# Spatial-gating products moved from the projection PSUM ring to the transpose ring and interleaved with the first half of the gate projection

A Trainium2 kernel in raw Bass, reviewed for correctness before it was run.

## The reference

~~~python
import functools
import jax, jax.numpy as jnp
from jax import lax
import numpy as np
D_MODEL = 1024
BATCH = 1
SEQ = 512
DEPTH = 1
DEC_BATCH = 8
DEC_SEQ = 8
PAST_LEN = 2048
PAGE_SIZE = 128
A_GROUPS = ((128, 1), (512, 4), (2048, 16))
A_N_GROUPS = 3
A_HEADS = 8
A_HEAD_DIM = 64
A_WIDTH = A_HEADS * A_HEAD_DIM
A_STEPS = 128
A_BLOCK = 128
B_CHUNK = 128
B_GROUPS = 8
B_WIDTH = D_MODEL
B_GROUP_DIM = B_WIDTH // B_GROUPS
MOE_GROUPS = 4
MOE_EXPERTS_PER_GROUP = 4
MOE_EXPERTS = MOE_GROUPS * MOE_EXPERTS_PER_GROUP
MOE_TOP_K = 2
MOE_HIDDEN = 512
EPS = 1e-6
IN_COLS = 3 * A_N_GROUPS * A_WIDTH + 2 * B_WIDTH + 2 * D_MODEL
kernel_name = 'hybrid_dilated_attn_sgu_hmoe_step'
def alibi_slopes():
    n = A_N_GROUPS * A_HEADS
    e = jnp.arange(1, n + 1, dtype=jnp.float32)
    return jnp.exp2(-8.0 * e / n).reshape(A_N_GROUPS, A_HEADS)
def adaln(c, w, b, n):
    mod = jax.nn.silu(c) @ w + b
    return jnp.split(mod, n, axis=-1)
def rmsnorm_mod(x, gain, shift, scale):
    xf = x.astype(jnp.float32)
    y = xf * lax.rsqrt(jnp.mean(jnp.square(xf), axis=-1, keepdims=True) + EPS)
    y = y * gain.astype(jnp.float32) * (1.0 + scale[:, None, :].astype(jnp.float32)) + shift[:, None, :].astype(jnp.float32)
    return y.astype(x.dtype)
def layernorm(x, g, b):
    xf = x.astype(jnp.float32)
    mu = jnp.mean(xf, axis=-1, keepdims=True)
    var = jnp.mean(jnp.square(xf - mu), axis=-1, keepdims=True)
    return ((xf - mu) * lax.rsqrt(var + EPS) * g.astype(jnp.float32) + b.astype(jnp.float32)).astype(x.dtype)
def in_projection(h, w_in):
    z = h @ w_in
    b, s, _ = z.shape
    n_qkv = 3 * A_N_GROUPS * A_WIDTH
    qkv = z[..., :n_qkv].reshape(b, s, 3, A_N_GROUPS, A_HEADS, A_HEAD_DIM)
    o = n_qkv
    u = jax.nn.gelu(z[..., o:o + B_WIDTH])
    v = jax.nn.gelu(z[..., o + B_WIDTH:o + 2 * B_WIDTH])
    o = o + 2 * B_WIDTH
    ga = jax.nn.sigmoid(z[..., o:o + D_MODEL])
    gb = jax.nn.sigmoid(z[..., o + D_MODEL:o + 2 * D_MODEL])
    return qkv, u, v, ga, gb
def dilated_attn_prompt(q, k, v, dil, slopes):
    b, s, h, dh = q.shape
    n_steps = s // dil
    nb = -(-n_steps // A_BLOCK)
    pad = nb * A_BLOCK - n_steps
    def to_blocks(t):
        t = t.reshape(b, n_steps, dil, h, dh)
        t = jnp.pad(t, ((0, 0), (0, pad), (0, 0), (0, 0), (0, 0)))
        return t.reshape(b, nb, A_BLOCK, dil, h, dh)
    def with_prev(t):
        prev = jnp.pad(t[:, :-1], ((0, 0), (1, 0), (0, 0), (0, 0), (0, 0), (0, 0)))
        return jnp.concatenate([prev, t], axis=2)
    qb = to_blocks(q)
    kc = with_prev(to_blocks(k))
    vc = with_prev(to_blocks(v))
    scores = jnp.einsum('bnqrhd,bnkrhd->bnrhqk', qb, kc, preferred_element_type=jnp.float32) * (dh ** -0.5)
    qi = jnp.arange(A_BLOCK)[:, None]
    ki = jnp.arange(2 * A_BLOCK)[None, :]
    delta = qi + A_BLOCK - ki
    band = (delta >= 0) & (delta <= A_STEPS)
    has_prev = (jnp.arange(nb) > 0)[:, None, None] | (ki >= A_BLOCK)[None]
    valid = band[None] & has_prev
    dist = (delta * dil).astype(jnp.float32)
    scores = scores - slopes[:, None, None] * dist[None]
    scores = jnp.where(valid[None, :, None, None], scores, -jnp.inf)
    m = jnp.max(scores, axis=-1, keepdims=True)
    p = jnp.exp(scores - m)
    den = jnp.sum(p, axis=-1)
    o = jnp.einsum('bnrhqk,bnkrhd->bnqrhd', p, vc.astype(jnp.float32))
    den = jnp.transpose(den, (0, 1, 4, 2, 3))
    lse = jnp.transpose(m[..., 0], (0, 1, 4, 2, 3)) + jnp.log(den)
    o = o / den[..., None]
    o = o.reshape(b, nb * A_BLOCK, dil, h, dh)[:, :n_steps].reshape(b, s, h, dh)
    lse = lse.reshape(b, nb * A_BLOCK, dil, h)[:, :n_steps].reshape(b, s, h)
    return o, lse
def dilated_attn_sample(q, k_new, v_new, k_buf, v_buf, dil, slopes):
    buf, t, dh = k_buf.shape[1], q.shape[1], q.shape[-1]
    kc = jnp.concatenate([k_buf, k_new.astype(k_buf.dtype)], axis=1)
    vc = jnp.concatenate([v_buf, v_new.astype(v_buf.dtype)], axis=1)
    j = jnp.arange(A_STEPS + 1)
    idx = buf + jnp.arange(t)[:, None] - dil * j[None, :]
    valid = idx >= 0
    idx = jnp.maximum(idx, 0)
    kg = kc[:, idx]
    vg = vc[:, idx]
    scores = jnp.einsum('bthd,btjhd->bhtj', q, kg, preferred_element_type=jnp.float32) * (dh ** -0.5)
    scores = scores - slopes[:, None, None] * (dil * j).astype(jnp.float32)[None, None, :]
    scores = jnp.where(valid[None, None], scores, -jnp.inf)
    m = jnp.max(scores, axis=-1, keepdims=True)
    p = jnp.exp(scores - m)
    den = jnp.sum(p, axis=-1)
    o = jnp.einsum('bhtj,btjhd->bthd', p, vg.astype(jnp.float32)) / jnp.transpose(den, (0, 2, 1))[..., None]
    lse = jnp.transpose(m[..., 0] + jnp.log(den), (0, 2, 1))
    return o, lse
def combine_groups(outs, lses):
    w = jax.nn.softmax(jnp.stack(lses, axis=0), axis=0)
    return jnp.sum(w[..., None] * jnp.stack(outs, axis=0), axis=0)
def mixer_a_prompt(qkv, slopes):
    outs, lses, new_kv = [], [], []
    for g, (win, dil) in enumerate(A_GROUPS):
        q, k, v = qkv[:, :, 0, g], qkv[:, :, 1, g], qkv[:, :, 2, g]
        o, lse = dilated_attn_prompt(q, k, v, dil, slopes[g])
        outs.append(o)
        lses.append(lse)
        keep = min(win, q.shape[1])
        new_kv.append(jnp.stack([k[:, -keep:], v[:, -keep:]], axis=2))
    return combine_groups(outs, lses), new_kv
def mixer_a_sample(qkv, caches, slopes):
    outs, lses, new_kv = [], [], []
    for g, (win, dil) in enumerate(A_GROUPS):
        q, k, v = qkv[:, :, 0, g], qkv[:, :, 1, g], qkv[:, :, 2, g]
        kv_buf = caches[g]
        o, lse = dilated_attn_sample(q, k, v, kv_buf[:, :, 0], kv_buf[:, :, 1], dil, slopes[g])
        outs.append(o)
        lses.append(lse)
        new_kv.append(jnp.stack([k, v], axis=2))
    return combine_groups(outs, lses), new_kv
def spatial_gating(u, v, w_s, b_s):
    b, s, _ = v.shape
    cl = min(s, B_CHUNK)
    vb = v.reshape(b, s // cl, cl, B_GROUPS, B_GROUP_DIM)
    w = jnp.where(jnp.tril(jnp.ones((cl, cl), dtype=bool)), w_s[:, :cl, :cl], 0.0)
    mixed = jnp.einsum('gts,bnsgc->bntgc', w, vb) + jnp.transpose(b_s[:, :cl])[None, None, :, :, None]
    return u * mixed.reshape(b, s, B_WIDTH).astype(u.dtype)
def hier_moe(h, w_rg, b_rg, w_re, b_re, w_gate, w_up, w_down):
    b, s, d = h.shape
    x = h.reshape(b * s, d)
    g_logits = (x @ w_rg + b_rg).astype(jnp.float32)
    g_prob, g_idx = lax.top_k(jax.nn.softmax(g_logits, axis=-1), 1)
    e_logits = (jnp.einsum('nd,gde->nge', x, w_re) + b_re).astype(jnp.float32)
    e_logits = jnp.take_along_axis(e_logits, g_idx[:, :, None], axis=1)[:, 0]
    e_top, e_idx = lax.top_k(e_logits, MOE_TOP_K)
    weights = jax.nn.softmax(e_top, axis=-1) * g_prob
    expert = g_idx * MOE_EXPERTS_PER_GROUP + e_idx
    combine = jnp.einsum('nk,nke->ne', weights, jax.nn.one_hot(expert, MOE_EXPERTS, dtype=jnp.float32))
    hg = jnp.einsum('nd,edf->nef', x, w_gate)
    hu = jnp.einsum('nd,edf->nef', x, w_up)
    act = (jax.nn.silu(hg) * hu).astype(jnp.float32) * combine[:, :, None]
    y = jnp.einsum('nef,efd->nd', act.astype(x.dtype), w_down)
    return y.reshape(b, s, d)
def decoder_layer(x, c, attend, w_ada, b_ada, norm1_g, norm2_g, w_in, sgu_ln_g, sgu_ln_b, sgu_w, sgu_b,
                  w_pa, w_pb, w_o, w_rg, b_rg, w_re, b_re, w_gate, w_up, w_down):
    sh1, sc1, gt1, sh2, sc2, gt2 = adaln(c, w_ada, b_ada, 6)
    h = rmsnorm_mod(x, norm1_g, sh1, sc1)
    qkv, u, v, ga, gb = in_projection(h, w_in)
    o_a, new_kv = attend(qkv)
    vn = layernorm(v, sgu_ln_g, sgu_ln_b)
    o_b = spatial_gating(u, vn, sgu_w, sgu_b)
    b, s = x.shape[:2]
    pa = o_a.reshape(b, s, A_WIDTH).astype(x.dtype) @ w_pa
    pb = o_b @ w_pb
    x = x + gt1[:, None, :] * ((ga * pa + gb * pb) @ w_o)
    h = rmsnorm_mod(x, norm2_g, sh2, sc2)
    x = x + gt2[:, None, :] * hier_moe(h, w_rg, b_rg, w_re, b_re, w_gate, w_up, w_down)
    return x, new_kv, vn
def setup_inputs(seed: int = 0) -> dict:
    key = jax.random.key(seed)
    ks = iter(jax.random.split(key, 40))
    def nrm(shape, scale):
        return jax.random.normal(next(ks), shape, jnp.float32) * scale
    L, D = DEPTH, D_MODEL
    x_prompt = nrm((BATCH, SEQ, D), 1.0)
    x_sample = nrm((DEC_BATCH, DEC_SEQ, D), 1.0)
    cache_kv_w128 = nrm((L, DEC_BATCH, min(A_GROUPS[0][0], PAST_LEN), 2, A_HEADS, A_HEAD_DIM), 1.0)
    cache_kv_w512 = nrm((L, DEC_BATCH, min(A_GROUPS[1][0], PAST_LEN), 2, A_HEADS, A_HEAD_DIM), 1.0)
    cache_kv_w2048 = nrm((L, DEC_BATCH, min(A_GROUPS[2][0], PAST_LEN), 2, A_HEADS, A_HEAD_DIM), 1.0)
    c_prompt = nrm((BATCH, D), 1.0)
    c_sample = nrm((DEC_BATCH, D), 1.0)
    return {
        'x_prompt': x_prompt,
        'x_sample': x_sample,
        'cache_kv_w128': cache_kv_w128,
        'cache_kv_w512': cache_kv_w512,
        'cache_kv_w2048': cache_kv_w2048,
        'c_prompt': c_prompt,
        'c_sample': c_sample,
        'w_ada': nrm((L, D, 6 * D), 0.5 * D ** -0.5),
        'b_ada': nrm((L, 6 * D), 0.02),
        'norm1_g': 1.0 + nrm((L, D), 0.05),
        'norm2_g': 1.0 + nrm((L, D), 0.05),
        'w_in': nrm((L, D, IN_COLS), D ** -0.5),
        'sgu_ln_g': 1.0 + nrm((L, B_WIDTH), 0.05),
        'sgu_ln_b': nrm((L, B_WIDTH), 0.02),
        'sgu_w': jnp.tril(nrm((L, B_GROUPS, B_CHUNK, B_CHUNK), B_CHUNK ** -0.5)),
        'sgu_b': 1.0 + nrm((L, B_GROUPS, B_CHUNK), 0.1),
        'w_pa': nrm((L, A_WIDTH, D), A_WIDTH ** -0.5),
        'w_pb': nrm((L, B_WIDTH, D), B_WIDTH ** -0.5),
        'w_o': nrm((L, D, D), D ** -0.5),
        'w_route_group': nrm((L, D, MOE_GROUPS), D ** -0.5),
        'b_route_group': nrm((L, MOE_GROUPS), 0.01),
        'w_route_expert': nrm((L, MOE_GROUPS, D, MOE_EXPERTS_PER_GROUP), D ** -0.5),
        'b_route_expert': nrm((L, MOE_GROUPS, MOE_EXPERTS_PER_GROUP), 0.01),
        'w_gate': nrm((L, MOE_EXPERTS, D, MOE_HIDDEN), D ** -0.5),
        'w_up': nrm((L, MOE_EXPERTS, D, MOE_HIDDEN), D ** -0.5),
        'w_down': nrm((L, MOE_EXPERTS, MOE_HIDDEN, D), MOE_HIDDEN ** -0.5),
        'normf_g': 1.0 + nrm((D,), 0.05),
        'w_ada_final': nrm((D, 2 * D), 0.5 * D ** -0.5),
        'b_ada_final': nrm((2 * D,), 0.02),
    }
def reference(x_prompt, x_sample, cache_kv_w128, cache_kv_w512, cache_kv_w2048, c_prompt, c_sample,
              w_ada, b_ada, norm1_g, norm2_g, w_in, sgu_ln_g, sgu_ln_b, sgu_w, sgu_b, w_pa, w_pb, w_o,
              w_route_group, b_route_group, w_route_expert, b_route_expert, w_gate, w_up, w_down,
              normf_g, w_ada_final, b_ada_final):
    slopes = alibi_slopes()
    hp, hs = x_prompt, x_sample
    kv_p = ([], [], [])
    kv_s = ([], [], [])
    v_s = []
    for l in range(DEPTH):
        lw = (w_ada[l], b_ada[l], norm1_g[l], norm2_g[l], w_in[l], sgu_ln_g[l], sgu_ln_b[l], sgu_w[l], sgu_b[l],
              w_pa[l], w_pb[l], w_o[l], w_route_group[l], b_route_group[l], w_route_expert[l], b_route_expert[l],
              w_gate[l], w_up[l], w_down[l])
        attend_p = functools.partial(mixer_a_prompt, slopes=slopes)
        hp, new_p, _ = decoder_layer(hp, c_prompt, attend_p, *lw)
        attend_s = functools.partial(mixer_a_sample,
                                     caches=(cache_kv_w128[l], cache_kv_w512[l], cache_kv_w2048[l]),
                                     slopes=slopes)
        hs, new_s, vn_s = decoder_layer(hs, c_sample, attend_s, *lw)
        for g in range(A_N_GROUPS):
            kv_p[g].append(new_p[g])
            kv_s[g].append(new_s[g])
        v_s.append(vn_s)
    shp, scp = adaln(c_prompt, w_ada_final, b_ada_final, 2)
    y_prompt = rmsnorm_mod(hp, normf_g, shp, scp)
    shs, scs = adaln(c_sample, w_ada_final, b_ada_final, 2)
    y_sample = rmsnorm_mod(hs, normf_g, shs, scs)
    new_kv_w128_prompt = jnp.stack(kv_p[0], axis=0)
    new_kv_w512_prompt = jnp.stack(kv_p[1], axis=0)
    new_kv_w2048_prompt = jnp.stack(kv_p[2], axis=0)
    new_kv_w128_sample = jnp.stack(kv_s[0], axis=0)
    new_kv_w512_sample = jnp.stack(kv_s[1], axis=0)
    new_kv_w2048_sample = jnp.stack(kv_s[2], axis=0)
    new_sgu_v_sample = jnp.stack(v_s, axis=0)
    return (y_prompt, y_sample, new_kv_w128_prompt, new_kv_w512_prompt, new_kv_w2048_prompt,
            new_kv_w128_sample, new_kv_w512_sample, new_kv_w2048_sample, new_sgu_v_sample)
_drawn_inputs = setup_inputs
def setup_inputs(seed=0):
    import zlib
    import numpy as np
    out = dict(_drawn_inputs(seed))
    spreads = {}
    factors = {'cache_kv_w128': 5.943,
     'cache_kv_w512': 2.905,
     'norm2_g': 3.394,
     'sgu_ln_b': 2.753,
     'sgu_b': 4.274,
     'b_route_group': 8.0,
     'b_route_expert': 8.0,
     'cache_kv_w2048': 4.329}
    for name, (base, spread) in spreads.items():
        noise = np.random.default_rng([zlib.crc32(name.encode()), seed]).standard_normal(out[name].shape)
        drawn = base * np.exp(spread * noise) if base else spread * noise
        out[name] = __import__('jax').numpy.asarray(drawn.astype(out[name].dtype))
    for name, factor in factors.items():
        out[name] = (out[name] * factor).astype(out[name].dtype)
    return out
~~~

## The kernel before

This version passed the check below.

Parts that the change does not touch are left out, as marked.

~~~python
from contextlib import ExitStack
import numpy as np
import concourse.bass as bass
from concourse import mybir
F32 = mybir.dt.float32
F32R = mybir.dt.float32r
U32 = mybir.dt.uint32
ALU = mybir.AluOpType
ACT = mybir.ActivationFunctionType
AX = mybir.AxisListType
P = 128
D = 1024
KD = D // P
SEQ, NB, NT = 512, 8, 8
NS = NB * NT
TILES = 5
ROWS = [P] * 4 + [NS]
TOK = SEQ + NS
H, DH = 8, 64
AW = H * DH
DILS = (1, 4, 16)
WINS = (128, 512, 2048)
STEPS = 128
CH = 512
E_ALL, FF = 16, 512
CAP = 128
EROWS = 640
EPS = 1e-6
NEG = -1e30
SLOTS = 4
SLOT = 4096
HALF = SLOT // 2
NC_CLS = (1, 4, 8)
CLS0 = (0, 1, 5)
XT = 13
KEYS = STEPS + NT
KT_SLOTS = 10
QUADS = ((0, 1), (1, 5), (5, 9), (9, 13))
WORK = 14936
OW = AW + 16
def head_of(hp):
    return 2 * (hp % 4) + hp // 4
CST = {}
# ... lines 44 to 51 left out
CONST_W = const_layout()
# ... lines 53 to 162 left out
def build(nc, t, out):
    ctx = ExitStack()
    with ctx:
        def sem(name):
            return ctx.enter_context(nc.semaphore(name))
        def dram(name, shape, dt=F32):
            return nc.dram_tensor(name, shape, dt, kind="Internal").ap()
# ... lines 170 to 176 left out
        arena = ctx.enter_context(nc.sbuf_tensor("arena", [P, STAT0 + 672], F32))
        cst = ctx.enter_context(nc.sbuf_tensor("cst", [P, CONST_W], F32))
        kept, stat = arena[:, KEPT0:STAT0], arena[:, STAT0:STAT0 + 672]
        psum = ctx.enter_context(nc.psum_tensor("psum", [P, 8, CH], F32))
# ... lines 181 to 243 left out
        KT = at(MIX0, KT_SLOTS, 4, KEYS)
# ... lines 245 to 295 left out
        MOE_SLOTS = 6
# ... lines 297 to 306 left out
        LAST_BANKS = ((0, 1), (2, 3), (4, 7), (5, 6), (0, 1))
# ... lines 308 to 317 left out
        KV_OUTS = [4, 4 + 10, 4 + 10 + 10]
# ... lines 319 to 357 left out
            "x2_done", "y_zero", "y_zeroed", "spread_done", "y_gathered", "y_gated"))
        pool_turn = sem("pool_turn")
        x1_in, x1_done, h2_done, rt_in, rt_exp_in, rt_exp, mask_done, rows_done, zero_out, tok_out = (
            sem(n) for n in ("x1_in", "x1_done", "h2_done", "rt_in", "rt_exp_in", "rt_exp", "mask_done", "rows_done",
                             "zero_out", "tok_out"))
        vn_scaled = sem("vn_scaled")
        mix_hi, mix_lo = sem("mix_hi"), sem("mix_lo")
        sgub_in, ob_hi, ob_lo = sem("sgub_in"), sem("ob_hi"), sem("ob_lo")
        sq2, var2, sqrt2 = sem("sq2"), sem("var2"), sem("sqrt2")
        h2_out, wrt_zero, shift_in = sem("h2_out"), sem("wrt_zero"), sem("shift_in")
        z_done, sqa = pair("z_done"), sem("sqa")
        lgT_filled, lgT_out, before_done = sem("lgT_filled"), sem("lgT_out"), sem("before_done")
        hot_done, hot_filled, slot_ready = sem("hot_done"), sem("hot_filled"), sem("slot_ready")
        kv_out, abias_in, scored, exped, oin_in, lse_dif, lse_exp, oc_done = (
            sem(n) for n in ("kv_out", "abias_in", "scored", "exped",
                             "oin_in", "lse_dif", "lse_exp", "oc_done"))
        mm = Ring([psum[:, b, :] for b in range(5)], mm_filled, mm_act, mm_dve)
        ada_bank = psum[:, 5, :]
        tp = Ring([psum[:, b, :] for b in (6, 7, 5)], tp_filled, tp_act, tp_dve)
        tp.rotate((0, 1))
        tp.stage("c", 2, "dve")
        tp.stage("h", 2 * TILES, "act")
        tp.stage("mod", 1, "dve")
        mm.stage("v", 2 * TILES, "act")
        tp.stage("sgu", 3, "dve")
        tp.stage("rep", 1, "dve")
        mm.stage("u", 2 * TILES, "act")
        mm.stage("sgu", H, "dve")
        mm.stage("sgu4", 2, "dve")
        tp.stage("ob4", 2, "act")
        mm.stage("gb", 2 * TILES, "act")
        mm.stage("pb", 2 * TILES, "dve")
        GT = [(g, i, [i - 1, i] if g == 0 and i else [i]) for g in range(3) for i in range(4)]
        for g in range(3):
            if g == 0:
                mm.stage("q0", TILES, "act")
            mm.stage(f"k{g}", TILES, "dve")
            mm.stage(f"w{g}", TILES, "act")
            tp.stage(f"qk{g}", 1 + TILES, "act")
            for i in range(6):
                if i < 4:
                    mm.stage(f"s{g}{i}", 2 * len(GT[4 * g + i][2]), "dve")
                if i == 5 and g < 2:
                    mm.stage(f"q{g + 1}", TILES, "act")
                if i >= 2:
                    tp.stage(f"p{g}{i - 2}", 2 * len(GT[4 * g + i - 2][2]), "act")
                    mm.stage(f"o{g}{i - 2}", 1, "dve")
        PT_AT = 11
        KT_USER = ["act", "dve"] * 6 + ["act"]
        tp.rotate((0, 1, 2))
        for b in range(NB + 2):
            if b < NB:
                for x in range(XT):
                    if b and x == PT_AT:
                        tp.stage(f"pt{b - 1}", 1, "dve")
                    tp.stage(f"kt{b}x{x}", 1, KT_USER[x])
# ... lines 414 to 426 left out
        THIRD_LAST = max(m for m, used in enumerate(tp.at) if used == 2)
# ... lines 428 to 430 left out
        Z_ORDER = [z for i in range(TILES + 2) for z in ([(i, 0)] if i < TILES else []) + ([(i - 2, 1)] if i >= 2 else [])]
# ... lines 432 to 445 left out
        ADA_COLS = 4 * CH
        ada = [(w_ada, t["b_ada"][0], G) for G in range(3)] + [(w_adaf, t["b_ada_final"], 0)]
        QKV = 3 * 3 * AW
# ... lines 449 to 451 left out
        def put(name, last, *srcs):
# ... lines 453 to 455 left out
            split.extend([False] * len(srcs))
        def put_chunks(name, last, w, js, between=None):
            for j, pair_ in zip(js, last):
                for m, h in zip(pair_, halves(w, j)):
# ... lines 460 to 467 left out
        def tile_order(name, j):
            return (4, 0, 1, 2, 3) if paired(name, j) else (0, 1, 2, 3, 4)
        def bank_of(name, j, i):
            return mm.first[name] + TILES * j + tile_order(name, j).index(i)
        def projected(name, n=1):
# ... lines 473 to 507 left out
        N_SLOTS = len(stream)
# ... lines 509 to 513 left out
        LEADS = [(name, j, half) for name in sorted(S0, key=lambda a: S0[a][0]) for j in range(len(S0[name]) // 2)
# ... lines 515 to 523 left out
        PAIRS = E_ALL // 2
# ... lines 525 to 531 left out
        def wait_slot_read(eng, n):
            last = slot_last[n]
            if isinstance(last, tuple):
                eng.wait_ge(ada_read if last[0] == "ada" else tp_filled, last[1] + 1)
            else:
                eng.wait_ge(mm_filled, last + 1)
        def wait_samples_read(eng, n):
            if n in lead_of:
# ... lines 540 to 542 left out
                else:
                    mm.wait_filled(eng, bank_of(name, j, 4))
        def wait_keys_read(eng, n):
            b, x = divmod(n, XT)
            quad = [x < x1_ for _, x1_ in QUADS].index(True)
            if quad == 3:
                eng.wait_ge(mm_filled, mm.first[f"ss{b}"] + 1)
            else:
                eng.wait_ge(kt_read, 3 * b + quad + 1)
# ... lines 552 to 566 left out
        def _(sp):
# ... lines 568 to 606 left out
            GATE_READ, UP_READ, DOWN_READ = (gate_read, gate_filled), (up_read, up_filled), (y0_filled, y1_filled)
# ... lines 608 to 624 left out
        def _(pool):
# ... lines 626 to 730 left out
            pool.dma_start(mixc, mixd).then_inc(mix_back, 16)
            pool.dma_start(mix[0:NS, 4, :], mixd4).then_inc(mix_back, 16)
            load_modulation(pool, 0)
            mm.wait_emptied(pool, mm.first["pa"] + 9)
# ... lines 735 to 800 left out
        def _(pe):
# ... lines 802 to 804 left out
            def transposes(first, u, n, pieces):
                tp.wait_empty(pe, first + u)
                bank = tp.bank(first + u)
                for k, a in enumerate(pieces):
                    ins = nc.tensor.transpose(bank[0:a.shape[-1], k * n:k * n + a.shape[0]], a,
                                              c_("ident", a.shape[0])[:, 0:a.shape[0]])
                ins.then_inc(tp_filled, 1)
            def half_wait(n):
                pe.wait_ge(lo_done, halves_to[n])
# ... lines 814 to 820 left out
            def ada_step(G, k):
# ... lines 822 to 829 left out
                ins.then_inc(ada_read, 1)
            def project(name, lhs, j, g=0, ada_from=None, ahead=(None, None), at_=(1, 1), between=None):
                for half in range(2):
                    tiles = range(4) if paired(name, j) else range(TILES)
# ... lines 834 to 841 left out
            def samples_product(name, j, lhs, half):
# ... lines 843 to 848 left out
                for k in range(4):
                    for out_, cols in quarters(m):
                        ins = nc.tensor.matmul(out_, lhs[:, 4 * half + k, :], raw[:, k, cols],
                                               start=(half == 0 and k == 0), stop=(half == 1 and k == 3))
                ins.then_inc(samples_read if half == 0 else mm_filled, 1)
            def half_product(name, lhs, j, g, half, i):
                n = S0[name][2 * j + half]
# ... lines 856 to 879 left out
            def turn_rows(rows):
# ... lines 881 to 883 left out
                for q in range(4):
                    ins = nc.tensor.transpose(tp.bank(m)[:, q * P:(q + 1) * P], rows[:, q * P:(q + 1) * P], c_("ident"))
                ins.then_inc(tp_filled, 1)
            pe.wait_ge(const_in, 16)
            pe.wait_ge(silu_done, 1)
# ... lines 889 to 901 left out
            H_PARTS = (hT, hT_lo)
            def first_rows(n):
                half_wait(n)
                _, w_hi, w_lo = half_slot(n)
                for i in range(4):
                    mm.wait_empty(pe, bank_of("v", 0, i))
                for k in range(4):
                    pe.wait_ge(h_lo, k + 1)
                    for i in range(4):
                        rows = slice(i * P, (i + 1) * P)
                        three_passes(mm.bank(bank_of("v", 0, i)), hT[:, k, rows], hT_lo[:, k, rows], w_hi[:, k, :],
                                     w_lo[:, k, :], k == 0, False)
            first_rows(S0["v"][0])
            pe.wait_ge(h4_lo_set, 1)
            half_product("v", H_PARTS, 0, 0, 0, 4)
            pe.wait_ge(h_lo, KD)
            for i in range(TILES):
                if i == 4:
                    samples_product("v", 1, h4_raw, 0)
                half_product("v", H_PARTS, 0, 0, 1, i)
            project("v", H_PARTS, 1, ahead=(("v", 1, h4_raw), ("u", 0, h4_raw)))
            pe.wait_ge(sgu_in, 32)
            for half in range(2):
                transposes(tp.first["sgu"], half, P, [sguw[:, 4 * half + k, :] for k in range(4)])
            transposes(tp.first["sgu"], 2, H, [stat[0:H, 384:512]])
            tp.wait_emptied(pe, tp.first["sgu"] + 2)
            m = tp.first["rep"]
            tp.wait_empty(pe, m)
            nc.tensor.matmul(tp.bank(m)[0:NS, 0:NS], c_("rep", NT), sguT[0:NT, :, 0:NT], start=True, stop=True)
            nc.tensor.matmul(tp.bank(m)[0:NS, NS:NS + H], c_("rep", NT), sgubT[0:NT, :],
                             start=True, stop=True).then_inc(tp_filled, 1)
            project("u", H_PARTS, 0, ahead=(("u", 0, h4_raw), ("u", 1, h4_raw)), at_=(1, 2))
            project("u", H_PARTS, 1, ahead=(("u", 1, h4_raw), None))
            tp.wait_emptied(pe, tp.first["rep"])
            for g in range(H):
                m = mm.first["sgu"] + g
                mm.wait_empty(pe, m)
                for i in range(4):
                    if g == 0:
                        pe.wait_ge(vn_done, i + 1)
                    ins = nc.tensor.matmul(mm.bank(m)[:, i * P:(i + 1) * P], mix[:, i, g * P:(g + 1) * P], sguT[:, g, :],
                                           start=True, stop=True)
                ins.then_inc(mm_filled, 1)
            pe.wait_ge(vn_done, TILES)
            for half in range(2):
                m = mm.first["sgu4"] + half
                mm.wait_empty(pe, m)
                for k in range(4):
                    g = 4 * half + k
                    ins = nc.tensor.matmul(mm.bank(m)[0:NS, k * P:(k + 1) * P], sguTs[0:NS, g, :],
                                           mix[0:NS, 4, g * P:(g + 1) * P], start=True, stop=True)
                ins.then_inc(mm_filled, 1)
            project("gb", H_PARTS, 0, ahead=(None, ("gb", 1, h4_raw)), at_=(4, 4))
            mm.wait_emptied(pe, mm.first["sgu4"] + 1)
            for half in range(2):
                transposes(tp.first["ob4"], half, NS, [x0[0:NS, 4, (4 * half + k) * P:(4 * half + k + 1) * P] for k in range(4)])
            def ob4_turned(half, i):
                if half == 1 and i == 1:
                    tp.wait_emptied(pe, tp.first["ob4"] + 1)
            project("gb", H_PARTS, 1, ahead=(("gb", 1, h4_raw), ("pb", 0, ob4_raw)), at_=(1, 2), between=ob4_turned)
            pe.wait_ge(ob_lo, 2)
            project("pb", None, 0, ahead=(("pb", 0, ob4_raw), ("pb", 1, ob4_raw)))
            project("pb", None, 1, ahead=(("pb", 1, ob4_raw), ("q0", 0, h4_raw)))
            def tile_scores(g, i, keys):
                for kk, kt in enumerate(keys):
                    for par in range(2):
                        m = mm.first[f"s{g}{i}"] + 2 * kk + par
                        mm.wait_empty(pe, m)
                        for j in range(4):
                            ins = nc.tensor.matmul(mm.bank(m)[:, j * P:(j + 1) * P],
                                                   qT[64 * par:64 * par + 64, j, i * P:(i + 1) * P],
                                                   kT[64 * par:64 * par + 64, j, kt * P:(kt + 1) * P],
                                                   start=True, stop=True)
                        ins.then_inc(mm_filled, 1)
            def tile_values(g, i, keys):
                nk = len(keys)
                pe.wait_ge(exped, 4 * g + i + 1)
                for kk in range(nk):
                    for par in range(2):
                        transposes(tp.first[f"p{g}{i}"], 2 * kk + par, P,
                                   [scs[i % 2][:, 4 * par + j, kk * P:(kk + 1) * P] for j in range(4)])
# ... lines 983 to 986 left out
                for hp in range(H):
# ... lines 988 to 990 left out
                    for kk, kt in enumerate(keys):
                        ins = nc.tensor.matmul(mm.bank(m)[:, h * DH:(h + 1) * DH], pT[:, kk, hp, :],
                                               vn[:, kt, h * DH:(h + 1) * DH], start=(kk == 0), stop=(kk == nk - 1))
                ins.then_inc(mm_filled, 1)
            def ahead_of(x, y):
                return ((x, 0, h4_raw), (y, 0, h4_raw) if y else None)
            project("q0", H_PARTS, 0, ada_from=0, ahead=ahead_of("q0", "k0"), at_=(3, 3))
            for g in range(3):
                project(f"k{g}", H_PARTS, 0, g=g, ada_from=2, ahead=ahead_of(f"k{g}", f"w{g}"), at_=(3, 3))
                project(f"w{g}", H_PARTS, 0, g=g, ada_from=4, ahead=ahead_of(f"w{g}", None), at_=(3, 3))
                mm.wait_emptied(pe, bank_of(f"q{g}", 0, 4))
                transposes(tp.first[f"qk{g}"], 0, NS, [qn4[0:NS, k * P:(k + 1) * P] for k in range(4)])
                mm.wait_emptied(pe, mm.first[f"k{g}"] + TILES - 1)
# ... lines 1004 to 1032 left out
            def turn_exponentials(b):
# ... lines 1034 to 1039 left out
                pe.wait_ge(pn_ready, b + 1)
                nc.tensor.transpose(bank[0:3 * NT, 3 * P:4 * P], pnew, c_("ident")).then_inc(tp_filled, 1)
            def quad_scores(b, quad):
                m = mm.first[f"ss{b}"]
# ... lines 1044 to 1051 left out
                for j in range(4):
                    for x in range(x0_, x1_):
                        r = slice(0, P) if quad == 0 else slice(32 * (x - x0_), 32 * (x - x0_) + 32)
                        ins = nc.tensor.matmul(mm.bank(m)[r, cols], Qm[:, b % 2 * 2048 + quad * 512 + j * P:b % 2 * 2048 + quad * 512 + (j + 1) * P][:, r],
                                               KT[:, (XT * b + x) % KT_SLOTS, j, :], start=(first and j == 0),
                                               stop=(last and j == 3))
                ins.then_inc(mm_filled if quad == 3 else kt_read, 1)
            def scores(b):
                lead = (3, 7, 11, 13)
# ... lines 1061 to 1070 left out
            def attend(b):
# ... lines 1072 to 1084 left out
                for quad in (1, 2, 3):
                    for x in range(*QUADS[quad]):
                        r = slice(32 * (x - QUADS[quad][0]), 32 * (x - QUADS[quad][0]) + 32)
                        p = pT01[:, 1, r] if quad == 1 else pT2[:, quad - 2, r]
                        ins = nc.tensor.matmul(so[r, :], p, values(x), start=False, stop=(quad == 3))
                ins.then_inc(mm_filled, 1)
            def gather_heads(b):
                u = tp.first[f"ot{b}"]
                mm.wait_emptied(pe, mm.first[f"so{b}"])
                tp.wait_empty(pe, u)
                for j in range(4):
                    ins = nc.tensor.matmul(tp.bank(u)[:, j * NT:(j + 1) * NT], om[:, j * P:(j + 1) * P],
                                           c_("seltok"), start=True, stop=True)
                ins.then_inc(tp_filled, 1)
            pe.wait_ge(ada_out, 4)
            for b in range(NB + 2):
# ... lines 1101 to 1124 left out
            for c in range(2):
                if c == 1:
# ... lines 1127 to 1130 left out
                    for k in range(KD):
                        ins = nc.tensor.matmul(tp.bank(u)[0:9, 0:20], shiftT[:, k, :], wrt[:, k, 0:20],
                                               start=(k == 0), stop=(k == KD - 1))
                    ins.then_inc(tp_filled, 1)
                for i in range(TILES):
                    m = mm.first["pa"] + TILES * c + i
                    mm.wait_empty(pe, m)
                    for j in range(4):
# ... lines 1139 to 1141 left out
                        else:
                            for out_, cols in quarters(m):
                                ins = nc.tensor.matmul(out_, oT[:, j, SEQ:TOK], wpa[:, j, c * CH:(c + 1) * CH][:, cols],
                                                       start=(j == 0), stop=(j == 3))
                    ins.then_inc(mm_filled, 1)
            u = tp.first["shift"] + 2
            tp.wait_emptied(pe, u - 1)
            tp.wait_empty(pe, u)
            nc.tensor.matmul(tp.bank(u)[:, 0:20], c_("selmod", 9)[:, 0:P], shift_lg9, start=True, stop=True)
            nc.tensor.matmul(tp.bank(u)[0:NS, 20:40], c_("selmod", 9)[:, P:P + NS], shift_lg9, start=True, stop=True
                             ).then_inc(tp_filled, 1)
            for i in range(TILES):
                if i == 0:
# ... lines 1155 to 1225 left out
            nc.tensor.matmul(tp.bank(m)[:, 80:96], c_("ones"), earlier[:, TILES, :], start=True, stop=True
                             ).then_inc(tp_filled, 1)
            mm.wait_emptied(pe, len(mm.users) - 1)
            keep_warm(2)
# ... lines 1230 to 1237 left out
            X, GATE, UP, AT, Y = (psum[:, 0, :], psum[:, 1, :]), psum[:, 2, :], psum[:, 3, :], psum[:, 4, :], (
# ... lines 1239 to 1300 left out
            for i in range(TILES):
# ... lines 1302 to 1307 left out
                for c in range(2):
# ... lines 1309 to 1311 left out
                    if i == 0:
                        pe.wait_ge((y0_out, y1_out)[c], rounds * (2 * PAIRS) + 1)
                    nc.tensor.matmul(u, spread[:, 2, i, 0:n], yb[:, 1, cols], start=False, stop=True).then_inc(y_gathered, 1)
        @block.scalar
        def _(act):
# ... lines 1317 to 1365 left out
            for k in range(KD):
# ... lines 1367 to 1369 left out
                if k == KD // 2 - 1:
                    act.wait_ge(h4_set, 1)
                    nc.scalar.activation(h4, h4_raw, ACT.Copy).then_inc(h4_hi, 1)
                    split_to(S0["v"][1])
            split_to(S0["v"][3])
            def empty_tiles(name, j, dst, func, cols, scale=1.0, turned=None):
                for i in tile_order(name, j):
                    n = ROWS[i]
                    if i == 4 and paired(name, j):
                        empty_samples(bank_of(name, j, 4), dst[0:NS, 4, cols], func, scale)
                    elif turned is not None and i < 4:
                        empty(mm, bank_of(name, j, i), turned[:, cols.start // P + i, :], P, func, scale)
                    else:
                        empty(mm, bank_of(name, j, i), dst[0:n, i, cols], n, func, scale)
            for j in range(2):
                split_to(S0["v"][3] + 2 * j)
                empty_tiles("v", j, mix, ACT.Gelu_apprx_tanh, slice(j * CH, (j + 1) * CH))
            split_to(S0["u"][3])
            act.wait_ge(lnvar, 1)
            nc.scalar.activation(lnr, lnr, ACT.Sqrt).then_inc(lnsqrt, 1)
            for j in range(2):
                split_to(S0["u"][3] + 2 * j)
                empty_tiles("u", j, x0, ACT.Gelu_apprx_tanh, slice(j * CH, (j + 1) * CH), turned=xc)
            act.wait_ge(vout, 16)
            for j in range(2):
                split_to(S0["gb"][3] + 2 * j)
                empty_tiles("gb", j, mix, ACT.Sigmoid, slice(j * CH, (j + 1) * CH), turned=mixc)
                if j == 0:
                    for half in range(2):
                        turn_in(tp.first["ob4"], half, NS, ob4_raw[:, 4 * half:4 * half + 4, :])
                    for half in range(2):
                        mm.wait_emptied(act, mm.first["sgu"] + 4 * half + 3)
                        nc.scalar.activation(obP[half][0], xc[:, 4 * half:4 * half + 4, :], ACT.Copy).then_inc(ob_hi, 1)
            split_to(S0["q0"][1])
            def copy_q(g):
                empty_samples(bank_of(f"q{g}", 0, 4), qn4[0:NS, :], ACT.Copy, scale=DH ** -0.5)
                for i in range(4):
                    if i == 1:
                        split_to(S0[f"k{g}"][0])
                    m = bank_of(f"q{g}", 0, i)
                    dst, src = qT[:, i, :], mm.bank(m)
                    if g:
                        dst, src = dst.rearrange("p (r n) -> p n r", r=4), src.rearrange("p (n r) -> p n r", r=4)
                    empty(mm, m, dst, P, ACT.Copy, scale=DH ** -0.5, src=src)
            def exponentials(g, i, keys):
                nk, job, sc = len(keys), 4 * g + i, scs[i % 2]
                act.wait_ge(scored, job + 1)
                for hp in range(H):
                    ins = nc.scalar.activation(sc[:, hp, 0:nk * P], sc[:, hp, 0:nk * P], ACT.Exp,
                                               bias=oe[:, job % 3, AW + hp:AW + hp + 1],
                                               accum_out=oe[:, job % 3, AW + H + hp:AW + H + hp + 1])
                ins.then_inc(exped, 1)
            def turned(g, i, keys):
                for kk in range(len(keys)):
                    for par in range(2):
                        turn_in(tp.first[f"p{g}{i}"], 2 * kk + par, P, pT[:, kk, 4 * par:4 * par + 4, :])
            act.wait_ge(mix_out, 16 * TILES)
            copy_q(0)
            for g in range(3):
# ... lines 1429 to 1569 left out
            def ahead_high(h):
                act.wait_ge(ahead_in[h], 16)
                act.wait_ge((gate_read, gate_filled)[h], 1)
                nc.scalar.activation(expert_half(h)[1], ahead[h], ACT.Copy).then_inc(e_hi, 1)
            def expert(n, par, after, first=False):
                for c in range(2):
# ... lines 1576 to 1607 left out
        def _(dve):
# ... lines 1609 to 1613 left out
            V = nc.vector
# ... lines 1615 to 1623 left out
            def turn_lo(first, u, n, hi, lo, copies=1):
                turned_by_act[0] += copies
                dve.wait_ge(turned_hi, turned_by_act[0])
                V.tensor_tensor(lo, tp.bank(first + u)[:, 0:4 * n].rearrange("p (k n) -> p k n", k=4), hi,
                                ALU.subtract).then_inc(tp_dve, 1)
            V.memset(stat[:, 152:256], 1.0).then_inc(stat_set, 1)
            dve.wait_ge(stat_set, 1)
# ... lines 1631 to 1633 left out
            tp.wait_filled(dve, m)
            V.tensor_copy(cT[:, :, 0:9], tp.bank(m)[:, 0:KD * 9].rearrange("p (k n) -> p k n", n=9)).then_inc(tp_dve, 1)
            tp.wait_filled(dve, m + 1)
            V.tensor_copy(gainT, tp.bank(m + 1)[:, 0:KD]).then_inc(tp_dve, 1)
            dve.wait_ge(sq_done, TILES)
            V.tensor_scalar(rs, ss, 1.0 / D, EPS, ALU.mult, ALU.add).then_inc(var_done, 1)
# ... lines 1640 to 1650 left out
            for c in range(2):
# ... lines 1652 to 1654 left out
                ins = V.tensor_copy(modT[:, 0, ks, :], turned[:, c, :, 0:9])
            ins.then_inc(tp_dve, 1)
            split_to(S0["v"][0])
            def rows_low(k):
# ... lines 1659 to 1668 left out
            dve.wait_ge(h4_hi, 1)
            V.tensor_tensor(h4_lo, h4_raw, h4, ALU.subtract).then_inc(h4_lo_set, 1)
            split_to(S0["v"][1])
            for k in range(KD // 2, KD):
                rows_low(k)
            split_to(S0["u"][0])
            for half in range(2):
                m = tp.first["sgu"] + half
                tp.wait_filled(dve, m)
                V.tensor_tensor(sguT[:, 4 * half:4 * half + 4, :], tp.bank(m)[:, :].rearrange("p (g n) -> p g n", g=4),
                                c_("tril").unsqueeze(1).to_broadcast([P, 4, P]), ALU.mult).then_inc(tp_dve, 1)
            m = tp.first["sgu"] + 2
            tp.wait_filled(dve, m)
            V.tensor_copy(sgubT, tp.bank(m)[:, 0:H]).then_inc(tp_dve, 1)
            for i in (4, 0, 1, 2, 3):
                n = ROWS[i]
                if i == 2:
                    split_to(S0["u"][1])
                mm.wait_emptied(dve, bank_of("v", 1, i))
                for half in range(2):
                    ins = V.bn_stats(bns[0:n, i, 6 * half:6 * half + 6], mix[0:n, i, half * CH:(half + 1) * CH])
                own(ins)
                own(V.bn_aggr(mv[0:n, i, :], bns[0:n, i, :]))
                ins = V.tensor_scalar(lnr[0:n, i:i + 1], mv[0:n, i, 1:2], EPS, None, ALU.add)
            ins.then_inc(lnvar, 1)
            m = tp.first["rep"]
            tp.wait_filled(dve, m)
            V.tensor_copy(sgubTs[0:NS, :], tp.bank(m)[0:NS, NS:NS + H]).then_inc(dve_step, 1)
            steps[0] += 1
            V.tensor_tensor(sguTs[0:NS].rearrange("p g (b t) -> p g b t", b=NB),
                            tp.bank(m)[0:NS, 0:NS].rearrange("p (g t) -> p g t", g=H).unsqueeze(2).to_broadcast([NS, H, NB, NT]),
                            c_("blkt", NS).rearrange("p (b t) -> p b t", b=NB).unsqueeze(1).to_broadcast([NS, H, NB, NT]),
                            ALU.mult).then_inc(tp_dve, 1)
            dve.wait_ge(lnsqrt, 1)
            own(V.reciprocal(lnr, lnr))
            dve.wait_ge(ln_in, 32)
            for i in range(TILES):
                n = ROWS[i]
                v = mix[0:n, i, :]
                if i in (2, 4):
                    split_to(S0["u"][2 + i // 4])
                own(V.tensor_scalar(v, v, mv[0:n, i, 0:1], lnr[0:n, i:i + 1], ALU.subtract, ALU.mult))
                V.tensor_tensor(v, v, lng[0:n, :], ALU.mult).then_inc(vn_scaled, 1)
            split_to(S0["gb"][1])
            dve.wait_ge(sgub_in, 16)
            dve.wait_ge(vn_scaled, TILES)
            for g in range(H):
                m = mm.first["sgu"] + g
                mm.wait_filled(dve, m)
                s = sgu_sum[:, g % 2, :]
                own(V.tensor_tensor(s.rearrange("p (i t) -> p i t", i=4), mm.bank(m).rearrange("p (i t) -> p i t", i=4),
                                    sgub[:, g, :].unsqueeze(1).to_broadcast([P, 4, P]), ALU.add))
                V.tensor_tensor(xc[:, g, :], s, xc[:, g, :], ALU.mult).then_inc(mm_dve, 1)
            for half in range(2):
                m = mm.first["sgu4"] + half
                mm.wait_filled(dve, m)
                for k in range(4):
                    g = 4 * half + k
                    u = x0[0:NS, 4, g * P:(g + 1) * P]
                    ins = V.scalar_tensor_tensor(out=u, in0=mm.bank(m)[0:NS, k * P:(k + 1) * P], scalar=sgubTs[0:NS, g:g + 1],
                                                 in1=u, op0=ALU.add, op1=ALU.mult)
                ins.then_inc(mm_dve, 1)
            split_to(S0["gb"][2])
            dve.wait_ge(y_zeroed, 16 * (2 * TOK // P))
            for half in range(2):
                dve.wait_ge(ob_hi, half + 1)
                V.tensor_tensor(obP[half][1], xc[:, 4 * half:4 * half + 4, :], obP[half][0], ALU.subtract).then_inc(ob_lo, 1)
                if half == 0:
                    split_to(S0["gb"][3])
            split_to(S0["pb"][0])
            for j in range(2):
                split_to(S0["pb"][1 + 2 * j])
                for i in tile_order("pb", j):
                    n = ROWS[i]
                    m = bank_of("pb", j, i)
                    x = mixc[:, 4 * j + i, :] if i < 4 else mix[0:n, i, j * CH:(j + 1) * CH]
                    if i == 1:
                        split_to((S0["pb"][2], S0["q0"][0])[j])
                    mm.wait_filled(dve, m)
                    mm.wait_emptied(dve, bank_of("gb", j, i))
                    for src, cols in quarters(m) if i == 4 else [(mm.bank(m), slice(0, CH))]:
                        ins = V.tensor_tensor(x[:, cols], src, x[:, cols], ALU.mult)
                    ins.then_inc(mm_dve, 1)
            def add_bias(g, i, keys):
                nk, job, sc = len(keys), 4 * g + i, scs[i % 2]
                if i >= 2:
                    tp.wait_filled(dve, tp.first[f"p{g}{i - 1}"] - 1)
                for kk in range(nk):
                    for par in range(2):
# ... lines 1758 to 1760 left out
                        V.tensor_tensor(sc[:, 4 * par:4 * par + 4, kk * P:(kk + 1) * P],
                                        mm.bank(m)[:, :].rearrange("p (j n) -> p j n", j=4),
                                        abias[:, kind, 4 * par:4 * par + 4, :], ALU.add).then_inc(mm_dve, 1)
                if job >= 3:
                    dve.wait_ge(o_out[job % 3], 16 * (job // 3))
                mm.wait_emptied(dve, mm.first[f"s{g}{i}"] + 2 * nk - 1)
                V.tensor_reduce(oe[:, job % 3, AW:AW + H], sc[:, :, 0:nk * P], AX.X, ALU.max,
                                negate=True).then_inc(scored, 1)
            def copy_out(g, i):
                m = mm.first[f"o{g}{i}"]
                mm.wait_filled(dve, m)
                V.tensor_copy(oe[:, (4 * g + i) % 3, 0:AW], mm.bank(m)[:, :]).then_inc(mm_dve, 1)
            def ada_rows(G):
                dve.wait_ge(rowbias_in[(G - 1) % 2], 64 * ((G + 1) // 2))
# ... lines 1775 to 1780 left out
            for g in range(3):
# ... lines 1782 to 1784 left out
                for i in tile_order(f"k{g}", 0):
# ... lines 1786 to 1790 left out
                    for src, cols in quarters(m) if i == 4 else [(mm.bank(m), slice(0, CH))]:
                        ins = V.tensor_copy(kn[0:n, i, cols], src)
                    ins.then_inc(mm_dve, 1)
                split_to(S0[f"w{g}"][1])
                dve.wait_ge(abias_in, 16 * (g + 2))
# ... lines 1796 to 1842 left out
            def place_exponentials(c):
# ... lines 1844 to 1850 left out
                for v in range(2):
                    ins = V.tensor_copy(pT2[:, v, :].rearrange("p (q x) -> p q x", q=4)[:, :, H * v:H * v + H],
                                        bank[:, 2 * P:3 * P].rearrange("p (q x) -> p q x", q=4)[:, :, H * v:H * v + H])
                ins.then_inc(tp_dve, 1)
            key_copy = copy_keys(tp, KT, kTs, wait_keys_read)
            own(V.memset(pT2, 0.0))
# ... lines 1857 to 1859 left out
            for b in range(NB + 1):
                if b == NB:
                    split_to(S0["ga0"][1])
                if b < NB:
# ... lines 1864 to 1876 left out
                    V.tensor_tensor(ssc[:, b % 2, :, :], mm.bank(m)[:, 0:3 * KEYS].rearrange("p (g n) -> p g n", g=3),
                                    sbias, ALU.add).then_inc(mm_dve, 1)
                    mm.wait_emptied(dve, m)
                    nm = snm[:, b % 2, :]
# ... lines 1881 to 1903 left out
                if b >= 1:
# ... lines 1905 to 1907 left out
                    if c:
                        tp.wait_filled(dve, tp.first[f"ot{c - 1}"])
                    V.tensor_tensor(om, mm.bank(m), c_("dmask"), ALU.mult).then_inc(mm_dve, 1)
                if b == 0:
                    group_weights()
            split_to(S0["wo"][1])
            u = tp.first["shift"]
            tp.wait_filled(dve, u)
            V.tensor_copy(shiftT, tp.bank(u)[:, 0:9 * KD].rearrange("p (k n) -> p k n", k=KD)).then_inc(tp_dve, 1)
            dve.wait_ge(mix_back, 32)
            def mix_low(c):
# ... lines 1919 to 1921 left out
            for c in range(2):
                if c == 1:
                    tp.wait_filled(dve, u + 1)
                    V.tensor_tensor(shift_lg9, tp.bank(u + 1)[0:9, 0:20], brt[0:9, :], ALU.add).then_inc(tp_dve, 1)
                for i in range(TILES):
                    n = ROWS[i]
# ... lines 1928 to 1930 left out
                    mm.wait_filled(dve, m)
                    mm.wait_emptied(dve, bank_of(f"ga{c}", 0, i))
                    for src, cols in quarters(m) if i == 4 else [(mm.bank(m), slice(0, CH))]:
                        ins = V.tensor_tensor(s_[:, cols], src, s_[:, cols], ALU.mult)
# ... lines 1935 to 2153 left out
_INS = ["x_prompt", "x_sample", "cache_kv_w128", "cache_kv_w512", "cache_kv_w2048", "c_prompt", "c_sample", "w_ada",
# ... lines 2155 to 2157 left out
_OUTS = [(1, SEQ, D), (NB, NT, D)] + [(1, 1, min(w, SEQ), 2, H, DH) for w in WINS] + [(1, NB, NT, 2, H, DH)] * 3 + [
    (1, NB, NT, D)]
def kernel(**inputs):
# ... lines 2161 to 2169 left out
    for name, a in given.items():
        arrays[f"in_{name}_dram"] = a
        t[name] = nc.dram_tensor(f"in_{name}_dram", a.shape, _mybir.dt.from_np(a.dtype), kind="ExternalInput").ap()
    outs = [nc.dram_tensor(f"out_{i}_dram", s, _mybir.dt.float32, kind="ExternalOutput").ap() for i, s in enumerate(_OUTS)]
# ... lines 2174 to 2181 left out
~~~

## The change

The spatial-gating matmuls used ten turns of the five-bank projection ring, so the tensor engine had to wait for the vector engine before it could start the `gb` projection. The change gives these products their own stages, `mixed` and `mixed4`, in the transpose ring. It issues them between the tiles of the first half of `gb` column block 0, so that projection work covers the vector engine's gating arithmetic. The waits on the `u` values, which used to follow from the shared ring, are now written out.

~~~diff
--- before.py
+++ after.py
@@ -381,10 +381,10 @@
         mm.stage("v", 2 * TILES, "act")
         tp.stage("sgu", 3, "dve")
         tp.stage("rep", 1, "dve")
         mm.stage("u", 2 * TILES, "act")
-        mm.stage("sgu", H, "dve")
-        mm.stage("sgu4", 2, "dve")
+        tp.stage("mixed", H, "dve")
+        tp.stage("mixed4", 2, "dve")
         tp.stage("ob4", 2, "act")
         mm.stage("gb", 2 * TILES, "act")
         mm.stage("pb", 2 * TILES, "dve")
         GT = [(g, i, [i - 1, i] if g == 0 and i else [i]) for g in range(3) for i in range(4)]
@@ -932,28 +932,35 @@
                              start=True, stop=True).then_inc(tp_filled, 1)
             project("u", H_PARTS, 0, ahead=(("u", 0, h4_raw), ("u", 1, h4_raw)), at_=(1, 2))
             project("u", H_PARTS, 1, ahead=(("u", 1, h4_raw), None))
             tp.wait_emptied(pe, tp.first["rep"])
-            for g in range(H):
-                m = mm.first["sgu"] + g
-                mm.wait_empty(pe, m)
+            def mixed(g):
+                m = tp.first["mixed"] + g
+                tp.wait_empty(pe, m)
                 for i in range(4):
                     if g == 0:
                         pe.wait_ge(vn_done, i + 1)
-                    ins = nc.tensor.matmul(mm.bank(m)[:, i * P:(i + 1) * P], mix[:, i, g * P:(g + 1) * P], sguT[:, g, :],
+                    ins = nc.tensor.matmul(tp.bank(m)[:, i * P:(i + 1) * P], mix[:, i, g * P:(g + 1) * P], sguT[:, g, :],
                                            start=True, stop=True)
-                ins.then_inc(mm_filled, 1)
-            pe.wait_ge(vn_done, TILES)
-            for half in range(2):
-                m = mm.first["sgu4"] + half
-                mm.wait_empty(pe, m)
-                for k in range(4):
-                    g = 4 * half + k
-                    ins = nc.tensor.matmul(mm.bank(m)[0:NS, k * P:(k + 1) * P], sguTs[0:NS, g, :],
-                                           mix[0:NS, 4, g * P:(g + 1) * P], start=True, stop=True)
-                ins.then_inc(mm_filled, 1)
-            project("gb", H_PARTS, 0, ahead=(None, ("gb", 1, h4_raw)), at_=(4, 4))
-            mm.wait_emptied(pe, mm.first["sgu4"] + 1)
+                ins.then_inc(tp_filled, 1)
+            def mixed_samples():
+                pe.wait_ge(vn_done, TILES)
+                for half in range(2):
+                    m = tp.first["mixed4"] + half
+                    tp.wait_empty(pe, m)
+                    for k in range(4):
+                        g = 4 * half + k
+                        ins = nc.tensor.matmul(tp.bank(m)[0:NS, k * P:(k + 1) * P], sguTs[0:NS, g, :],
+                                               mix[0:NS, 4, g * P:(g + 1) * P], start=True, stop=True)
+                    ins.then_inc(tp_filled, 1)
+            def mixed_between(half, i):
+                if half == 0 and i < 4:
+                    mixed(2 * i)
+                    mixed(2 * i + 1)
+                elif half == 0:
+                    mixed_samples()
+            project("gb", H_PARTS, 0, ahead=(None, ("gb", 1, h4_raw)), at_=(4, 4), between=mixed_between)
+            tp.wait_emptied(pe, tp.first["mixed4"] + 1)
             for half in range(2):
                 transposes(tp.first["ob4"], half, NS, [x0[0:NS, 4, (4 * half + k) * P:(4 * half + k + 1) * P] for k in range(4)])
             def ob4_turned(half, i):
                 if half == 1 and i == 1:
@@ -1397,9 +1404,9 @@
                 if j == 0:
                     for half in range(2):
                         turn_in(tp.first["ob4"], half, NS, ob4_raw[:, 4 * half:4 * half + 4, :])
                     for half in range(2):
-                        mm.wait_emptied(act, mm.first["sgu"] + 4 * half + 3)
+                        tp.wait_emptied(act, tp.first["mixed"] + 4 * half + 3)
                         nc.scalar.activation(obP[half][0], xc[:, 4 * half:4 * half + 4, :], ACT.Copy).then_inc(ob_hi, 1)
             split_to(S0["q0"][1])
             def copy_q(g):
                 empty_samples(bank_of(f"q{g}", 0, 4), qn4[0:NS, :], ACT.Copy, scale=DH ** -0.5)
@@ -1712,23 +1719,25 @@
             split_to(S0["gb"][1])
             dve.wait_ge(sgub_in, 16)
             dve.wait_ge(vn_scaled, TILES)
             for g in range(H):
-                m = mm.first["sgu"] + g
-                mm.wait_filled(dve, m)
+                m = tp.first["mixed"] + g
+                mm.wait_emptied(dve, bank_of("u", g // 4, g % 4))
+                tp.wait_filled(dve, m)
                 s = sgu_sum[:, g % 2, :]
-                own(V.tensor_tensor(s.rearrange("p (i t) -> p i t", i=4), mm.bank(m).rearrange("p (i t) -> p i t", i=4),
+                own(V.tensor_tensor(s.rearrange("p (i t) -> p i t", i=4), tp.bank(m).rearrange("p (i t) -> p i t", i=4),
                                     sgub[:, g, :].unsqueeze(1).to_broadcast([P, 4, P]), ALU.add))
-                V.tensor_tensor(xc[:, g, :], s, xc[:, g, :], ALU.mult).then_inc(mm_dve, 1)
+                V.tensor_tensor(xc[:, g, :], s, xc[:, g, :], ALU.mult).then_inc(tp_dve, 1)
             for half in range(2):
-                m = mm.first["sgu4"] + half
-                mm.wait_filled(dve, m)
+                m = tp.first["mixed4"] + half
+                mm.wait_emptied(dve, bank_of("u", half, 4))
+                tp.wait_filled(dve, m)
                 for k in range(4):
                     g = 4 * half + k
                     u = x0[0:NS, 4, g * P:(g + 1) * P]
-                    ins = V.scalar_tensor_tensor(out=u, in0=mm.bank(m)[0:NS, k * P:(k + 1) * P], scalar=sgubTs[0:NS, g:g + 1],
+                    ins = V.scalar_tensor_tensor(out=u, in0=tp.bank(m)[0:NS, k * P:(k + 1) * P], scalar=sgubTs[0:NS, g:g + 1],
                                                  in1=u, op0=ALU.add, op1=ALU.mult)
-                ins.then_inc(mm_dve, 1)
+                ins.then_inc(tp_dve, 1)
             split_to(S0["gb"][2])
             dve.wait_ge(y_zeroed, 16 * (2 * TOK // P))
             for half in range(2):
                 dve.wait_ge(ob_hi, half + 1)
~~~

## The check

The check is the build for the chip, then a run in the instruction-level simulator with its race detector on. The run must end, and the outputs must be finite and agree with the reference within bounds. The ways it can end:

A. it passes
B. a data race: two accesses to the same memory (SBUF, PSUM or DRAM) that nothing orders, a PSUM bank conflict among them
C. a semaphore race: a wait that different increments can meet, or an increment or clear that is not ordered with a wait and can change what the wait sees
D. deadlock or hang: instructions wait on each other for ever, whether the build finds the cycle, the simulator stops, or the run times out
E. NaN or inf turns up in an output or on the way
F. wrong values: finite, but they differ from the reference by more than the check allows
G. a read of memory that was never written or still holds another tile's data, or an access out of bounds
H. the build refuses the kernel: no space, an operand or instruction that the hardware rules do not allow, or a check of the builder such as low-precision accumulation
I. the chip stops the program with an error

## The review, before the run

**Ring bookkeeping.** The transpose ring before the new stages holds c 2, h 10, mod 1, sgu 3 and rep 1, so indices 0 to 16. `mixed` takes 17–24, `mixed4` 25–26 and `ob4` 27–28. Ten extra turns leave the two-bank parity unchanged. In the projection ring `gb` moves from 30 to 20, and ten is a multiple of five, so banks there do not move either. The tensor engine issues rep, mixed, mixed4, ob4 in stage order. The vector engine's `tp_dve` increments also follow that order: sgu 3, rep 1, mixed 8, mixed4 2. Visible thresholds come from `first[...]`, so the later shift is absorbed.

**Are all ten products issued?** `mixed_samples()` runs only when `between` sees `i == 4` in half 0. `project` uses `range(4)` for a paired block and `range(TILES)` otherwise. Nothing runs `("gb", 0, ...)` ahead: `u` block 1 ends with `None`, and `gb` block 0 begins with `None` and uses `at_=(4, 4)`. So the block is unpaired and tile 4 is visited. The counts are 4×2 mixed and 2 mixed4, matching the vector loops.

**Bank reuse.** `tp.wait_empty(pe, m)` for 17 and 18 waits for 15 and 16, both vector users. After that each turn waits for the one two earlier. For a `mixed` turn, the vector engine increments only after the multiply into `xc`, and the preceding `own` add has by then finished reading the bank. The open `gb` accumulations lie in psum banks 0–4 and the mixed outputs in 6–7, so a `start=True` in one cannot clear the other's written bits.

**u values.** ACT writes `xc[:, 4*j+i, :]` from `bank_of("u", j, i)`. The new wait uses `bank_of("u", g // 4, g % 4)`, which is exactly that writer. The sample rows `x0[0:NS, 4, ...]` are guarded by `bank_of("u", half, 4)`. `bank_of` accounts for the paired order 4,0,1,2,3. Without these waits the move would race, because the old ring implied them.

**Overwriting `mix`.** ACT's `gb` sigmoid writes `mixc` and `mix[0:NS, 4, ...]`, and `mixc` may share storage with the normalized `v` that the mixed products read. A `gb` block 0 bank is counted filled only at the end of half 1. All mixed matmuls are issued in half 0, so ACT's fill wait orders its writes after those reads. `vout` still guards the output copy.

**Deadlock.** Mixed turns need the vector engine past `split_to(S0["gb"][1])`. That covers both weight halves of `gb` block 0. Neither is a lead, so no samples product holds them back. ACT reaches `S0["u"][3] + 2`, which is `gb[1]` if `gb` follows `u` in the stream, before it empties `u` block 1. The `gb` banks 20–24 wait only for `u` turns 15–19. In the mixed loops the vector engine waits for `u` being emptied and for mixed fills, neither of which needs `gb` half 1. `split_to(S0["gb"][2])`, which does need later tensor work, comes after both loops. No cycle is found.

**Consumers.** ACT waits for `mixed + 4*half + 3` before copying `xc` into `obP`. The tensor engine waits for `mixed4 + 1` before transposing `x0`. Both name the last writer.

**Least trusted place.** Formerly any `gb` block 0 fill implied that `sgu4` had been emptied, since half 0 of tile 4 needed that bank. Now it implies only mixed 0–7, because turns 25 and 26 wait for 23 and 24. The vector engine may still be reading `sgubTs` and updating `x0[0:NS, 4]` while ACT empties `gb` block 0. ACT's visible destinations there are `mixc` and `mix`, which the mixed4 vector step does not read. The window closes at `tp.wait_emptied(pe, tp.first["mixed4"] + 1)`. Only an unseen alias or an unseen use of the old stage names would break this.

**Numerics.** Operands, layouts and operation order are unchanged. The outputs stay fp32 in one 512-column bank.

Chances: A 87, B 4, C 1, D 3, E 0.5, F 1.5, G 0.5, H 2, I 0.5.

Forecast: A

## The result

The version passed the check. It also gave the right result on a Trainium2 chip.

## An earlier try

An earlier version of this change failed with a data race:

~~~text
RaceCondition: Single-core race (core 0)
READ(arena) without proper synchronization with prior op WRITE(arena) which is Activation instruction #68, but this READ is only synchronized with Activation instructions through #67.
Prior Instruction I-6781 : ACT Activation wait:S[mm_filled]>=20 out=[dt.float32@arena_set+41472:[[51704, 128], [1, 512]]] in=[dt.float32@psum_set+2048:[[4096, 128], [1, 512]], 0, 1, 0] func=ActivationFunctionType.Gelu_apprx_tanh  update:S[mm_act]++1
Current Instruction I-7918 : DVE TensorTensor wait:S[dve_step]>=28 out=[dt.float32@arena_set+41472:[[51704, 128], [1, 512]]] in=[dt.float32@arena_set+36352:[[51704, 128], [1, 512]], dt.float32@arena_set+41472:[[51704, 128], [1, 512]]] op=AluOpType.mult  update:S[tp_dve]++1
~~~

From that version to this one:

~~~diff
--- before.py
+++ after.py
@@ -1715,25 +1715,27 @@
                 if i in (2, 4):
                     split_to(S0["u"][2 + i // 4])
                 own(V.tensor_scalar(v, v, mv[0:n, i, 0:1], lnr[0:n, i:i + 1], ALU.subtract, ALU.mult))
                 V.tensor_tensor(v, v, lng[0:n, :], ALU.mult).then_inc(vn_scaled, 1)
             split_to(S0["gb"][1])
             dve.wait_ge(sgub_in, 16)
             dve.wait_ge(vn_scaled, TILES)
             for g in range(H):
                 m = tp.first["mixed"] + g
+                mm.wait_emptied(dve, bank_of("u", g // 4, g % 4))
                 tp.wait_filled(dve, m)
                 s = sgu_sum[:, g % 2, :]
                 own(V.tensor_tensor(s.rearrange("p (i t) -> p i t", i=4), tp.bank(m).rearrange("p (i t) -> p i t", i=4),
                                     sgub[:, g, :].unsqueeze(1).to_broadcast([P, 4, P]), ALU.add))
                 V.tensor_tensor(xc[:, g, :], s, xc[:, g, :], ALU.mult).then_inc(tp_dve, 1)
             for half in range(2):
                 m = tp.first["mixed4"] + half
+                mm.wait_emptied(dve, bank_of("u", half, 4))
                 tp.wait_filled(dve, m)
                 for k in range(4):
                     g = 4 * half + k
                     u = x0[0:NS, 4, g * P:(g + 1) * P]
                     ins = V.scalar_tensor_tensor(out=u, in0=tp.bank(m)[0:NS, k * P:(k + 1) * P], scalar=sgubTs[0:NS, g:g + 1],
                                                  in1=u, op0=ALU.add, op1=ALU.mult)
                 ins.then_inc(tp_dve, 1)
             split_to(S0["gb"][2])
             dve.wait_ge(y_zeroed, 16 * (2 * TOK // P))
~~~

## Why

**The earlier try fixes the main point.** It lacked only the two `mm.wait_emptied(dve, bank_of("u", ...))` lines, and the detector stopped it. The writer was an ACT Gelu that waits for `mm_filled` >= 20, and the reader a DVE multiply that updates `tp_dve`. Both touch arena+41472. With the two lines added, the version passes.

**Which trip raced.** `v` takes projection turns 0–9 and `u` takes 10–19. A wait for 20 fills means turn 19, and psum+2048 is bank 4, which is 19 mod 5. The write covers 128 partitions, so turn 19 is not the sample tile. Block 1 of `u` therefore ran in the order 4, 0, 1, 2, 3, and turn 19 is i = 3, which ACT writes to `xc[:, 7, :]`. The reader is the multiply of g = 7.

**Why only that one.** Turn 20+i of `gb` reuses the bank of turn 15+i, so the tensor engine has seen that turn emptied before it starts the tile. `mixed_between` issues `mixed(6)` and `mixed(7)` at i = 3. By then turn 18 is known to be empty, and turn 19 is not. This matches "only synchronized with Activation instructions through #67", since turn 18 comes just before turn 19 on ACT. It assumes that `between` runs after the tile's wait; that code is left out, but the message fits it.

In the old code, `sgu` product g sat in turn 20+g of the same ring. Product 4 already waited for turn 19, so every later multiply was covered without a line of its own. Moving the products to the other ring kept their fill wait and, for g = 7, lost that side effect.

**What closes it.** `mm.wait_emptied(dve, bank_of("u", g // 4, g % 4))` names the writer of `xc[:, g, :]`. By the count above, g = 7 is the trip that needs it. The sample wait `bank_of("u", half, 4)` looks redundant, because the g = 7 wait has already passed turn 19. Each wait alone was not run.

**Banks and counts.** `mixed` holds transpose turns 17–24 and `mixed4` 25–26, alternating over banks 6 and 7. `tp.wait_empty(pe, m)` orders each product after the turn two earlier. For a `mixed` turn, DVE increments `tp_dve` only after the multiply, and that follows the `own` add which read the bank. The `gb` sums stay open in banks 0–4. A mixed product with `start=True` in one of those banks could have cleared their written bits.

**All products are issued.** Tiles 0–3 issue two each, and `elif half == 0` issues the sample products at tile 4. That tile is visited only because `gb` block 0 is not paired; a paired block uses `range(4)`. Pairing it would have left `mixed4` unfilled and DVE waiting. This was not run.

**Overwriting `mix`.** ACT writes `mix[0:NS, 4, ...]` and `mixc` after a `gb` fill. Those fills come in half 1, and every mixed product is issued in half 0 on the same engine. Had the interleaving run into half 1, ACT could have overwritten rows still to be read, through `mixc` only if it shares storage with `mix`. This was not run either.

**Not settled.** Most of `project`, the body of `paired` and the arena layout are not visible. No run shows whether the overlap gained time.

## On a chip

This version also gave the right result on a Trainium2 chip. By the skill's PSUM page, two engines on one bank and quadrant at the same time raise an error or return wrong data, and neither is held back. That safety rests on the ordering lines in the code, and one clean chip run shows only the timing it had.

## The review in hindsight

The forecast was right. The deciding step was "Without these waits the move would race, because the old ring implied them", and the earlier try confirms it: the race it reports is the `xc` multiply against ACT's Gelu write. The review also matched each wait to its writer through `bank_of`, including the paired order 4, 0, 1, 2, 3, which the 128-partition write at turn 19 bears out.

It did not count which trips needed the new waits. Turn 20+i waits for turn 15+i, and products 6 and 7 go out at i = 3, so the lines shown leave turn 19 as the one uncovered write, if `between` follows the tile's wait. The place it trusted least, the weaker link between a `gb` fill and the emptied `mixed4` turns, caused no failure. It had tied that doubt to an unseen alias or an unseen use of the old stage names.

## What to carry to other kernels

When work moves from one buffer ring to another, list what the old ring's reuse waits also ordered, such as a later operand written by an engine that emptied the same ring. Count turns to see which trip loses its cover; here the last of eight did while the first seven stayed ordered by the interleaved tiles. Then wait on the writer of that operand by name.
